# A change to a kernel

A Trainium2 kernel in raw Bass. Each change is traced through the code before it is run; then its result is given, and at the end why.

## The inputs

From the reference program:

~~~python
D_MODEL = 1024
BATCH = 1
SEQ = 128
DEPTH = 2
DEC_BATCH = 1
DEC_SEQ = 1024
PAST_LEN = 128
GRID_W = 64
N_HEADS = 8
N_KV_HEADS = 2
HEAD_DIM = 64
ATTN_WIDTH = N_HEADS * HEAD_DIM
KV_WIDTH = N_KV_HEADS * HEAD_DIM
POOL_WIDTH = D_MODEL - ATTN_WIDTH
POOL_WINDOWS = (2, 4, 8, 16)
N_POOL_GROUPS = len(POOL_WINDOWS)
POOL_GROUP = POOL_WIDTH // N_POOL_GROUPS
FOURIER_WIDTH = D_MODEL // 4
N_FOURIER_GROUPS = 4
FOURIER_GROUP = FOURIER_WIDTH // N_FOURIER_GROUPS
CONV_WIDTH = D_MODEL - FOURIER_WIDTH
CONV_K = 3
D_FF = 2816
FFN_CONV_K = 3
ROPE_THETA = 10000.0
Q_BLOCK = 128
LN_EPS = 1e-6
RMS_EPS = 1e-6
N_EVEN = (DEPTH + 1) // 2
N_ODD = DEPTH // 2
N_ATTN_LAYERS = N_EVEN
IN_EVEN = ATTN_WIDTH + 2 * KV_WIDTH + POOL_WIDTH
IN_ODD = 3 * CONV_WIDTH + FOURIER_WIDTH
DEEPNORM_ALPHA = (2 * DEPTH) ** 0.25
DEEPNORM_BETA = (8 * DEPTH) ** -0.25
kernel_name = 'hybrid_diffusion_prefix_trunk_step'
_drawn_inputs = setup_inputs
def setup_inputs(seed: int = 0) -> dict:
    key = jax.random.key(seed)
    ks = iter(jax.random.split(key, 32))
    def nrm(shape, scale):
        return jax.random.normal(next(ks), shape, jnp.float32) * scale
    D = D_MODEL
    return {
        'x_prompt': nrm((BATCH, SEQ, D), 1.0),
        'x_sample': nrm((DEC_BATCH, DEC_SEQ, D), 1.0),
        'cache_k': nrm((DEC_BATCH, N_ATTN_LAYERS, PAST_LEN, N_KV_HEADS, HEAD_DIM), 1.0),
        'cache_v': nrm((DEC_BATCH, N_ATTN_LAYERS, PAST_LEN, N_KV_HEADS, HEAD_DIM), 1.0),
        'c': nrm((DEC_BATCH, D), 1.0),
        'c_ctx': nrm((D,), 1.0),
        'w_ada': nrm((DEPTH, D, 6 * D), D ** -0.5),
        'b_ada': nrm((DEPTH, 6 * D), 0.02),
        'w_in_even': nrm((N_EVEN, D, IN_EVEN), D ** -0.5),
        'q_norm_g': 1.0 + nrm((N_EVEN, HEAD_DIM), 0.02),
        'k_norm_g': 1.0 + nrm((N_EVEN, HEAD_DIM), 0.02),
        'w_pool': nrm((N_EVEN, N_POOL_GROUPS, POOL_GROUP, POOL_GROUP), POOL_GROUP ** -0.5),
        'pool_scale': 1.0 + nrm((N_EVEN, POOL_WIDTH), 0.02),
        'w_in_odd': nrm((N_ODD, D, IN_ODD), D ** -0.5),
        'conv_w': nrm((N_ODD, CONV_K, CONV_WIDTH), CONV_K ** -0.5),
        'conv_b': nrm((N_ODD, CONV_WIDTH), 0.02),
        'w_out': nrm((DEPTH, D, D), D ** -0.5 * DEEPNORM_BETA),
        'w_up': nrm((DEPTH, D, 2 * D_FF), D ** -0.5),
        'ffn_conv_w': nrm((DEPTH, FFN_CONV_K, D_FF), FFN_CONV_K ** -0.5),
        'ffn_conv_b': nrm((DEPTH, D_FF), 0.02),
        'w_down': nrm((DEPTH, D_FF, D), D_FF ** -0.5 * DEEPNORM_BETA),
        'ln_g': 1.0 + nrm((DEPTH, 2, D), 0.02),
        'ln_b': nrm((DEPTH, 2, D), 0.02),
    }
def setup_inputs(seed=0):
    import zlib
    import numpy as np
    out = dict(_drawn_inputs(seed))
    spreads = {}
    factors = {'cache_k': 8.0,
     'cache_v': 8.0,
     'q_norm_g': 8.0,
     'pool_scale': 25.532,
     'conv_b': 8.0,
     'ffn_conv_b': 8.0}
    for name, (base, spread) in spreads.items():
        noise = np.random.default_rng([zlib.crc32(name.encode()), seed]).standard_normal(out[name].shape)
        drawn = base * np.exp(spread * noise) if base else spread * noise
        out[name] = __import__('jax').numpy.asarray(drawn.astype(out[name].dtype))
    for name, factor in factors.items():
        out[name] = (out[name] * factor).astype(out[name].dtype)
    return out
~~~

## The kernel

This version passes the check below. Parts that the changes do not touch are left out, as marked.

~~~python
from contextlib import ExitStack
import numpy as np
import concourse.bass as bass
from concourse import mybir
F32 = mybir.dt.float32
F32R = mybir.dt.float32r
ALU = mybir.AluOpType
ACT = mybir.ActivationFunctionType
AX_X = mybir.AxisListType.X
P = 128
D = 1024
KD = D // P
CTX, LAT, PAST = 128, 1024, 128
TOK = CTX + LAT
NT = TOK // P
NQ = LAT // P
CH = 384
NCH = TOK // CH
HD, NH, NKV = 64, 8, 2
G = NH // NKV
# ... lines 21 to 23 left out
NPG = 4
# ... lines 25 to 35 left out
PIECES = [[(0, CTX, 1), (CTX, CH - CTX, CTX + 2)]] + [[(c * CH, CH, c * CH + 2)] for c in range(1, NCH)]
PPW = TOK + 24
# ... lines 38 to 43 stand in the diff
D_OUT0 = D_WPOOL + 1
D_DOWN0 = D_OUT0 + 4
# ... lines 46 to 51 left out
ADA_SLOTS = 6
# ... lines 53 to 63 left out
C_ID, C_EDGE, C_SELC, C_SELB, C_EPS, NCON = 0, 128, 192, 194, 450, 452
# ... lines 65 to 98 left out
def build(nc, t):
    ctx = ExitStack()
    with ctx:
        base = (nc.sbuf_base + 31) // 32 * 32
        REG = 8 * 2 * TOK * 4
        off_a, off_b = base, base + REG
        off_c = base + 2 * REG
        def at(name, shape, dt, off):
            return nc.alloc_sbuf_tensor_at(name, shape, dt, offset=off)
# ... lines 108 to 118 left out
        act_b = at("act_b", [P, KD, 2, TOK], F32R, off_b)
# ... lines 120 to 125 left out
        small = fixed("small", [P, 64])
# ... lines 127 to 131 left out
        off_s = end[0]
        dw = at("dw", [P, 2, 2, D], F32R, off_s)
        ident = con[:, C_ID:C_ID + P]
# ... lines 135 to 140 left out
        ada_w = [at(f"ada_w{i}", [P, ADA_SLOTS, 2, 512], F32, o) for i, o in enumerate((off_b, off_a + 45056))]
        ada_row = at("ada_row", [P, 3, 512], F32, off_s + 28672)
# ... lines 143 to 174 stand in the diff
        gb_mid = [at(f"gbm{l}", [P, 2, D], F32, o + 65536) for l, o in enumerate((off_a, off_b))]
        gb_end = [at(f"gbe{l}", [P, 2, D], F32, o + 36864) for l, o in enumerate((off_a, off_b))]
# ... lines 177 to 189 left out
        ps = ctx.enter_context(nc.psum_tensor("ps", [P, 8, 512], F32))
        sems = {}
        def sem(name):
            sems[name] = ctx.enter_context(nc.semaphore(name))
            return sems[name]
# ... lines 195 to 205 left out
        brow_mm, cols_done = sem("brow_mm"), sem("cols_done")
# ... lines 207 to 209 left out
        out_ld, out_hi, out_lo = sem("out_ld"), sem("out_hi"), sem("out_lo")
        out_done, out_evac = sem("out_done"), sem("out_evac")
        stat1, sd1, rs1, norm1, x1_rdy = (sem(x) for x in ("stat1", "sd1", "rs1", "norm1", "x1_rdy"))
        stat2, sd2, rs2, z_rdy = (sem(x) for x in ("stat2", "sd2", "rs2", "z_rdy"))
        zt_done, mod_done, act_hi, act_rdy = (sem(x) for x in ("zt_done", "mod_done", "act_hi", "act_rdy"))
        v_step, g_step = sem("v_step"), sem("g_step")
        pp_zero, pool_done = sem("pp_zero"), sem("pool_done")
        g_ld, past_ld = sem("g_ld"), sem("past_ld")
        rope_ld = [sem(f"rope_ld{i}") for i in range(2)]
# ... lines 219 to 229 stand in the diff
        down_done, down_added = sem("down_done"), sem("down_added")
        fi_hi, fc_done, fc_hi, fc_lo, pos_hi, pos_lo = (sem(x) for x in (
            "fi_hi", "fc_done", "fc_hi", "fc_lo", "pos_hi", "pos_lo"))
        ch_rdy, cp_rdy, cm_rdy, cm_hi, cm_lo = (sem(x) for x in ("ch_rdy", "cp_rdy", "cm_rdy", "cm_hi", "cm_lo"))
# ... lines 234 to 240 stand in the diff
        def dram_rows(ap, tile):
            return ap[bass.ds(tile * P, P), :]
        def u_source(n, f=None):
# ... lines 244 to 250 left out
            return w.rearrange("(k p) n -> p k n", p=P)[:, :, bass.ds(col, P)]
# ... lines 252 to 257 stand in the diff
        class Step:
            def __init__(self, base, i=None):
                self.base, self.i = base, i
# ... lines 261 to 268 left out
            def first(self, lag):
                return self.i is None and self.base == lag
        def ln_steps(eng, step, loop=lambda i: None):
            for s in range(3):
                step(Step(s))
            with eng.Fori(0, 2) as i:
                loop(i)
                for s in range(3, 6):
                    step(Step(s, i))
# ... lines 278 to 347 stand in the diff
        @block.sync
# ... lines 349 to 405 left out
                def step(tile, slot, used):
                    if i1 is not None:
                        sp.wait_ge(x1_rdy, tile + (NT * i1 + 1))
                        sp.dma_start(dram_rows(dst, tile), ln_y[:, slot, :]).then_inc(x_st[slot], 16)
                    if used is not None:
                        if i4 is not None:
                            sp.wait_ge(z_rdy, tile + (NT * i4 + 1))
                        if i1 is not None:
                            sp.wait_ge(x_st[slot], used * 16 + 48 * i1)
                        load(tile + 3, slot)
# ... lines 416 to 465 left out
                def __init__(self, l, u0, d0):
                    self.l, self.u0, self.d0 = l, u0, d0
# ... lines 468 to 530 left out
        def _(gp):
            for s, v in CREDITS:
                gp.sem_inc(s, v)
            gp.memset(pp[:], 0.0).then_inc(pp_zero, 1)
            chained = [0]
            def chain(ins):
                chained[0] += 1
                ins.then_inc(g_step, 1)
# ... lines 539 to 544 stand in the diff
                while width < w:
                    h = width // 2
                    cur, nxt = bufs[i % 2], bufs[(i + 1) % 2]
                    first, last = first + h, last - h
# ... lines 549 to 555 left out
                for j, (start, n) in enumerate(((8, CTX), (CTX + 16, LAT))):
                    chain(gp.tensor_scalar(nxt[:, start:start + n], cur[:, start:start + n], 1.0 / w, 0.0, ALU.mult, ALU.add))
                    o = gp.tensor_tensor(pp[:, g, start:start + n], nxt[:, start:start + n], pp[:, g, start:start + n], ALU.subtract)
                    if g == NPG - 1 and j == 1:
# ... lines 560 to 573 stand in the diff
                    gp.tensor_tensor(wo[0][:, k, 1, :], out_raw[0][:, n, :], wo[0][:, k, 0, :].bitcast(F32), ALU.subtract).then_inc(out_lo, 1)
            def ln_affine(kind):
                i1 = LN[kind]["i1"]
                gb = (gb_mid if kind.startswith("mid") else gb_end)[0 if kind.endswith("0") else 1]
                gp.wait_ge(gb_ld, 32 * (i1 + 1))
                def step(s):
                    if s.live(0):
                        gp.wait_ge(norm1, s.tile(0) + (NT * i1 + 1))
                        y = ln_y[:, s.slot(0), :]
                        gp.tensor_tensor(y, y, gb[:, 0, :], ALU.mult).then_inc(g_mul, 1)
                        gp.wait_ge(g_mul, s.tile(0) + (NT * i1 + 1))
                        gp.tensor_tensor(y, y, gb[:, 1, :], ALU.add).then_inc(x1_rdy, 1)
# ... lines 586 to 606 left out
        def _(act):
            def copy(o, i):
                return act.activation(o, i, ACT.Copy)
# ... lines 610 to 705 left out
            def heads(ap):
                return ap.rearrange("p (h d) -> p h d", d=HD)
            def k_round(src):
                copy(k4[:, :, 0, :].bitcast(F32R), src).then_inc(k_hi, 1)
            def kt_evac(idx, kb, bank):
                act.wait_ge(kt_tr, idx + 1)
                copy(kt[:, :, bass.ds(kb * P, P)], ps[:, 4 + bank, 0:256].rearrange("p (v t) -> p v t", v=2)).then_inc(kt_ev, 1)
            def qkv_tile(tile, par2, ctx_tile):
                qb, vb = 2 * par2, 2 * par2 + 1
                act.wait_ge(qkv_done, tile + 1)
                if not ctx_tile:
                    act.wait_ge(k_rdy, tile)
                act.activation(sq[:, 0:NH, :], heads(ps[:, qb, :]), ACT.Square)
                act.activation(sq[:, NH:, :], heads(ps[:, vb, 0:P]), ACT.Square).then_inc(sq_done, 1)
# ... lines 720 to 726 stand in the diff
                if ctx_tile:
                    k_round(heads(kv_out[:, 0, :]))
# ... lines 729 to 735 stand in the diff
                    kt_evac(tile + 1, tile - 1, 1 - par2)
            qkv_tile(0, 0, True)
            with act.Fori(0, NQ // 2) as i:
                for j in range(2):
# ... lines 740 to 807 stand in the diff
                for start, u0, n in ((8, 0, CTX), (CTX + 16, CTX, LAT)):
                    o = copy(ph[:, g, 0, u0:u0 + n], pp[:, g, start:start + n])
                o.then_inc(ph_hi, 1)
            def wo_hi(l, k, d0):
                if k in OUT_EXTRA and l == 0:
                    return
                if k in OUT_EXTRA:
                    act.wait_ge(out_ld, 64 * 2)
                    copy(wo[l][:, k, 0, :], out_raw[l][:, k - OUT_EXTRA[0], :]).then_inc(out_hi, 1)
# ... lines 817 to 833 left out
                def __init__(self, l, u0, d0):
                    self.l, self.u0, self.d0 = l, u0, d0
# ... lines 836 to 925 left out
        def _(v):
            class Chain:
                def __init__(self):
                    self.n, self.i, self.per, self.start = 0, None, 0, 0
# ... lines 930 to 939 left out
            def lo(dst, src, hi):
                return v.tensor_tensor(dst, src, hi.bitcast(F32), ALU.subtract)
            def heads(ap):
                return ap.rearrange("p (h d) -> p h d", d=HD)
# ... lines 944 to 1029 left out
            def qkv_tile(tile, par2, ctx_tile, half=None):
                qb, vb = 2 * par2, 2 * par2 + 1
                v.wait_ge(sq_done, tile + 1)
                v.tensor_reduce(small[:, 20:30], sq[:], AX_X, ALU.add).then_inc(ss_done, 1)
                v.wait_ge(qsd, tile + 1)
                chain(v.reciprocal(small[:, 44:54], small[:, 32:42]))
                v.tensor_tensor(xn[:, 0:NH, :], heads(ps[:, qb, :]), small[:, 44:52].unsqueeze(2).broadcast_to([P, NH, HD]), ALU.mult)
# ... lines 1037 to 1051 stand in the diff
                slot = 1 - par2
                v.wait_ge(rope_ld[slot], half * 16 + 16)
# ... lines 1054 to 1061 left out
                v.tensor_tensor(xk[:], rope_a[:, NH:, :], rope_b[:, NH:, :], ALU.add).then_inc(k_rdy, 1)
# ... lines 1063 to 1067 left out
                for j in range(2):
                    qkv_tile(i * 2 + (j + 1), 1 - j, False, i)
# ... lines 1070 to 1130 stand in the diff
                    o = lo(ph[:, g, 1, u0:u0 + n], pp[:, g, start:start + n], ph[:, g, 0, u0:u0 + n])
                o.then_inc(ph_lo, 1)
            def wo_lo(l, k, d0):
                if k in OUT_EXTRA and l == 1:
                    v.wait_ge(out_hi, 4 + k - OUT_EXTRA[0] + 1)
                    lo(wo[l][:, k, 1, :], out_raw[l][:, k - OUT_EXTRA[0], :], wo[l][:, k, 0, :]).then_inc(out_lo, 1)
# ... lines 1137 to 1163 left out
                def __init__(self, l, u0, d0):
                    self.l, self.u0, self.d0 = l, u0, d0
# ... lines 1166 to 1281 left out
        def _(pe):
# ... lines 1283 to 1381 left out
            def qkv(tile):
# ... lines 1383 to 1385 left out
                for k in range(KD):
                    for a, w in PASSES:
# ... lines 1388 to 1390 left out
                        mm = pe.matmul(ps[:, 2 * par2 + 1, 0:256], x, wkv[:, k, w, :], start=st, stop=sp_)
                mm.then_inc(qkv_done, 1)
            def turn_keys(idx):
# ... lines 1394 to 1396 left out
                for kv in range(NKV):
                    mm = pe.transpose(ps[:, 4 + idx % 2, kv * P:(kv + 1) * P], k4[:, kv, :, :].rearrange("p a d -> p (a d)"), ident)
                mm.then_inc(kt_tr, 1)
# ... lines 1400 to 1403 left out
            for tile in range(2, NT):
# ... lines 1405 to 1467 stand in the diff
                if g >= 2:
                    pe.wait_ge(mix_ev, g - 1)
                for c in range(NCH):
                    for w, a in PASSES:
                        mm = pe.matmul(ps[:, 3 * (g % 2) + c, 0:CH], wp[:, w, g, :], ph[:, g, a, c * CH:(c + 1) * CH],
                                       start=(w, a) == (0, 0), stop=(w, a) == (1, 0))
                mm.then_inc(mix_done, 1)
# ... lines 1475 to 1484 left out
                def first(c):
                    pe.wait_ge(act_rdy, NT * (2 * l + 1) + 3 * (c + 1))
                    up_chunk(0, l, u0, 0, 0, c)
# ... lines 1488 to 1599 left out
~~~

## The check

Each version is built for the chip and then run in the instruction-level simulator with its race detector on. The run must end, and the outputs must be finite and agree with the reference within bounds. A version can fail by a data race, a semaphore race, a deadlock, NaN or inf, wrong values, a read of memory that it has not written, or a refusal by the build. The simulator fills memory that was never written with NaN and refuses most reads of bytes that still belong to an earlier tile. The race detector takes semaphore waits and drains, with what follows from them, as order. Queue order serves between TensorE's matmuls and transposes, except in the row-tile case below; on another engine it does not order a compute instruction's write after an earlier compute instruction's read, whatever the distance. It also counts as data races, when nothing orders them, two engines on one PSUM bank and 32-partition quadrant, reads included; two matmuls from different row tiles of one tiling mode into one bank and quadrant; and two Pool instructions in which different Q7 cores both read or both write the same 16 partitions, the cores being counted from each operand's start partition. A wait on an engine's compute instruction covers its earlier compute instructions. Most reads of SBUF or PSUM bytes last written under another tensor's name are refused, padding included.

## Change 1, to the kernel above

~~~diff
--- before.py
+++ after.py
@@ -38,6 +38,8 @@
 PPIECES = [[(0, CTX, 8), (CTX, CH - CTX, CTX + 16)]] + [[(c * CH, CH, c * CH + 16)] for c in range(1, NCH)]
 NKEY = LAT + PAST + CTX
 LKB = (LAT + PAST) // P
+TRI = 3
+NGR = 2 * (NQ + 1)
 U_POOL, U_FFN0, U_FOUR, U_CONV, U_FFN1 = 0, 4, 4 + 4 * NG, 6 + 4 * NG, 24 + 4 * NG
 D_QKV = 0
 D_WPOOL = D_QKV + KD + KD // 2
@@ -143,32 +145,37 @@
         bias_row = [at(f"bias_row{i}", [P, D], F32, off_s + 20480 + 4096 * i) for i in range(2)]
         prow = at("prow", [P, 4, P], F32, off_a)
         kt = at("kt", [P, NKV, NKEY], F32R, off_s)
-        vhl = at("vhl", [P, NKEY // P, NKV, 2, HD], F32R, off_s + 10240)
-        q_ctx = at("q_ctx", [P, NH, HD], F32, off_s + 20480)
-        k4 = at("k4", [P, NKV, 2, HD], F32, off_s + 22528)
-        xn = at("xn", [P, NH + NKV, HD], F32, off_s + 23552)
-        rope_a = at("rope_a", [P, NH + NKV, HD], F32, off_s + 26112)
-        rope_b = at("rope_b", [P, NH + NKV, HD], F32, off_s + 28672)
-        sq = at("sq", [P, NH + NKV, HD], F32, off_s + 31232)
-        rope_t = at("rope_t", [P, 2, 2, HD], F32, off_s + 33792)
-        kv_out = at("kv_out", [P, 2, P], F32, off_s + 34816)
-        kv_past = at("kv_past", [P, 2, P], F32, off_s + 35840)
-        g_row = at("g_row", [P, 2, HD], F32, off_s + 36864)
-        pool_t2 = at("pool_t2", [P, PPW], F32, off_s + 37376)
+        vv = at("vv", [P, NKEY // P, 2, 3, HD], F32R, off_s + 10240)
+        off_q = off_s + 25600
+        q_ctx = at("q_ctx", [P, NH, HD], F32, off_q)
+        rope_a = at("rope_a", [P, NH + NKV, HD], F32, off_q + 2048)
+        rope_b = at("rope_b", [P, NH + NKV, HD], F32, off_q + 4608)
+        sq = at("sq", [P, NH + NKV, HD], F32, off_q + 7168)
+        rope_t = at("rope_t", [P, 2, 2, HD], F32, off_q + 9728)
+        kv_out = at("kv_out", [P, 2, P], F32, off_q + 10752)
+        kv_past = at("kv_past", [P, 2, P], F32, off_q + 11776)
+        g_row = at("g_row", [P, 2, HD], F32, off_q + 12800)
+        pool_t2 = at("pool_t2", [P, PPW], F32, off_q + 13312)
+        q_two = at("q_two", [P, 2, G, 2, HD], F32, off_q + 6144)
+        xn = at("xn", [P, NH + NKV, HD], F32, off_b + 32768)
+        k4 = at("k4", [P, NKV, 2, HD], F32, off_b + 35328)
         pool_t1 = at("pool_t1", [P, PPW], F32, off_raw_u)
-        xk = at("xk", [P, NKV, HD], F32, off_s + 42112)
-        wp = at("wp", [P, 2, NPG, P], F32R, off_s + 24576)
-        mf = at("mf", [P, TOK], F32, off_s + 28672)
+        xk = at("xk", [P, NKV, HD], F32, off_b + 36352)
+        wp = at("wp", [P, 2, NPG, P], F32R, off_q + 2048)
+        mf = at("mf", [P, TOK], F32, off_q + 6144)
         wq = at("wq", [P, KD, 2, AW], F32R, off_b)
         wkv = at("wkv", [P, KD, 2, 2 * NKV * HD], F32R, off_uw)
         pp = at("pp", [P, NPG, PPW], F32, off_b + 36864)
         q_lat = at("q_lat", [P, NQ, AW], F32, off_b + 36864 + 18816)
-        pt = at("pt", [P, 2, LKB, G, P], F32R, off_a)
-        prob = at("prob", [P, 4, LAT + PAST], F32, off_a + 36864)
-        qs = at("qs", [P, G, 2, 2, HD], F32, off_a + 55296)
-        qt = at("qt", [P, 2, G, 2, P], F32R, off_a + 59392)
-        o_t = at("o_t", [P, G, P], F32, off_a + 67584)
-        o_f = at("o_f", [P, 2, P], F32, off_a + 69632)
+        p_exp = at("p_exp", [P, 2, TRI, G * P], F32, off_a)
+        p_top = at("p_top", [P, 3, TRI, G * P], F32R, off_a + 12288)
+        p_low = at("p_low", [P, 3, TRI, G * P], F32R, off_a + 30720)
+        q_top = at("q_top", [P, 2, G * P], F32R, off_a + 49152)
+        q_low = at("q_low", [P, 2, G * P], F32R, off_a + 53248)
+        kt_m = at("kt_m", [P, NKV, NKEY], F32R, off_a + 57344)
+        o_sums = at("o_sums", [P, G * P], F32, off_a + 67584)
+        o_inv = at("o_inv", [P, G * P], F32, off_a + 69632)
+        o_f = at("o_f", [P, 2, P], F32, off_a + 71680)
         ph = at("ph", [P, NPG, 2, TOK], F32R, off_a + 36864)
         out_raw = [at(f"out_raw{l}", [P, len(OUT_EXTRA), D], F32, o) for l, o in enumerate((off_uw, off_s))]
         wo = [at(f"wo{l}", [P, KD, 2, D], F32R, o) for l, o in enumerate((off_a, off_b))]
@@ -219,11 +226,11 @@
         qkv_done, qkv_free = sem("qkv_done"), sem("qkv_free")
         sq_done, ss_done, qsd, k_rdy, k_hi, k_lo = (sem(x) for x in ("sq_done", "ss_done", "qsd", "k_rdy", "k_hi", "k_lo"))
         kt_tr, kt_ev, v_hi, v_out, kv_st = (sem(x) for x in ("kt_tr", "kt_ev", "v_hi", "v_out", "kv_st"))
-        qs_hi, qs_lo, qt_tr = (sem(x) for x in ("qs_hi", "qs_lo", "qt_tr"))
-        s_done, mx_done, exp_done, rinv_done, p_rdy = (sem(x) for x in ("s_done", "mx_done", "exp_done", "rinv_done", "p_rdy"))
-        tr_done, th_hi = sem("tr_done"), sem("th_hi")
-        t_free = [sem(f"t_free{i}") for i in range(2)]
-        pv_done, o_cp, o_sum, m_hi, m_att = (sem(x) for x in ("pv_done", "o_cp", "o_sum", "m_hi", "m_att"))
+        v_one, km_rdy = sem("v_one"), sem("km_rdy")
+        q_dup, q_tr, q_hi, q_lo = sem("q_dup"), sem("q_tr"), sem("q_hi"), sem("q_lo")
+        s_done, mx_done, mx_tr, mx_row = sem("s_done"), sem("mx_done"), sem("mx_tr"), sem("mx_row")
+        st_done, exp_done, p_hi, p_lo, pv_done = (sem(x) for x in ("st_done", "exp_done", "p_hi", "p_lo", "pv_done"))
+        sum_cp, inv_done, o_mul, m_hi, m_att = (sem(x) for x in ("sum_cp", "inv_done", "o_mul", "m_hi", "m_att"))
         ph_hi, ph_lo, mix_done, mix_ev, mix_hi, mix_lo = (sem(x) for x in ("ph_hi", "ph_lo", "mix_done", "mix_ev", "mix_hi", "mix_lo"))
         pads, acc_zero = sem("pads"), sem("acc_zero")
         conv_done, silu_done, h_mul, h_hi, h_rdy = (sem(x) for x in ("conv_done", "silu_done", "h_mul", "h_hi", "h_rdy"))
@@ -234,7 +241,7 @@
         g_mul = sem("g_mul")
         CREDITS = [(u_split, 2), (up_done, 6), (bank_free[0], 3), (bank_free[1], 3), (d_split, 2), (d_used, 2),
                    (ada_used, ADA_SLOTS), (ada_bank, 3), (ada_st[0], 16), (ada_st[1], 16), (ada_st[2], 16), (conv_done, 1), (silu_done, 1), (h_mul, 3),
-                   (down_added, 2), (cp_rdy, 3), (cm_rdy, 3), (t_free[0], 1), (t_free[1], 1)]
+                   (down_added, 2), (cp_rdy, 3), (cm_rdy, 3)]
         xs = t["xs"]
         ada = t["ada"]
         w_conv = t["w_in_odd"][0].rearrange("(k p) n -> p k n", p=P)
@@ -252,6 +259,8 @@
         LN = {"in": dict(ph=0, i1=None, i4=0, im=None), "mid0": dict(ph=1, i1=0, i4=1, im=0),
               "end0": dict(ph=2, i1=1, i4=2, im=None), "mid1": dict(ph=3, i1=2, i4=3, im=1),
               "end1": dict(ph=4, i1=3, i4=None, im=None)}
+        def v_half(kb, a):
+            return vv[:, bass.ds(kb, 1), a, 0:3:2, :].rearrange("p b v d -> p (b v) d")
         def ada_stored(eng, n):
             for s in range(3):
                 eng.wait_ge(ada_st[s], 16 + 16 * len(range(s, n, 3)))
@@ -278,70 +287,28 @@
             loop(None)
             for s in range(9, 11):
                 step(Step(s))
-        class QTile:
-            def __init__(self, q, first=False, last=False):
-                self.q, self.first, self.last, self.ctx = q, first, last, q is None
-                self.middle = not (self.ctx or first)
-                self.steps = range(2, 11 if last else 10) if self.middle else range(-1, 11 if self.ctx else 10)
-                self.rounds = 1 if self.ctx else 3
+        class Group:
+            def __init__(self, g):
+                self.g, self.kv, self.ctx, self.q = g, g % 2, g < 2, g // 2 - 1
                 self.nk = 1 if self.ctx else LKB
-                self.head0 = 0 if self.ctx else q * NH + NH
-                self.unit0 = 0 if self.ctx else q * 2 + 2
-                self.round0 = 0 if self.ctx else q * (3 * NH) + NH
                 self.key0 = LAT + PAST if self.ctx else 0
-                order = [] if self.middle else [("q", 0, 0), ("q", 0, 1)]
-                for s in self.steps:
-                    if self.output(s) is not None:
-                        order.append(("o", self.output(s), 0))
-                    if has_trans(s):
-                        order += [("t", s - 2, r) for r in range(self.rounds)]
-                    if self.turns(s):
-                        order += [("q", (s - 1) // 4 + 1, r) for r in range(2)]
-                self.uses = {u: n for n, u in enumerate(order)}
-                if self.ctx:
-                    self.base, self.grow = 0, 0
-                elif first:
-                    self.base, self.grow = len(QTile(None).uses), 0
-                else:
-                    before, per = len(QTile(None).uses) + len(QTile(0, first=True).uses), 4 + 3 * NH + 2
-                    assert per % 2 == 0 and (last or len(self.uses) == per)
-                    self.base, self.grow = before - per, q * (per // 2)
-            def output(self, s):
-                return {6: 0, 10: 1}.get(s, -1 if s == 2 and self.middle else None)
-            def turns(self, s):
-                return s in (1, 5, 9) and not (s > 1 and (self.ctx or self.last))
-            def splits(self, s):
-                return s in (0, 4, 8) and not (s > 0 and (self.ctx or self.last))
-            def at(self, use):
-                if self.middle and use[:2] == ("q", 1):
-                    return self.base - 2 + use[2]
-                return self.base + self.uses[use]
-            def bank(self, use):
-                return self.at(use) % 2
-            def wait_bank(self, eng, use):
-                n = self.at(use)
-                eng.wait_ge(t_free[n % 2], self.grow + (n // 2 + 1))
-            def wait_evac(self, eng, use, back=0):
-                n = self.at(use) - back
-                eng.wait_ge(t_free[n % 2], self.grow + (n // 2 + 2))
-        def att_steps(eng, step, first):
-            for tile in (QTile(None), QTile(0, first=True)):
-                first(tile)
-                for s in tile.steps:
-                    step(tile, s)
-            with eng.Fori(1, NQ - 1) as q:
-                tile = QTile(q)
-                for s in tile.steps:
-                    step(tile, s)
-            tile = QTile(NQ - 1, last=True)
-            for s in tile.steps:
-                step(tile, s)
-        def has_score(tile, s):
-            return s + 1 < NH or not (tile.ctx or tile.last)
-        def has_exp(tile, s):
-            return s >= 0 and (s < NH or not (tile.ctx or tile.last))
-        def has_trans(s):
-            return 0 <= s - 2 < NH
+                self.sizes = [1] if self.ctx else [TRI] * (LKB // TRI)
+                self.s0 = g if self.ctx else 2 + (g - 2) * (LKB // TRI)
+                self.last = len(self.sizes) - 1
+                self.slot = g % 2
+                self.bank = 6 + g % 2
+                self.token = 0 if self.ctx else self.q + 1
+                self.out = slice(HD * self.kv, HD * self.kv + HD)
+                self.sum = slice(HD - HD * self.kv, P - HD * self.kv)
+            def turn(self, t):
+                return self.s0 + t
+            def blocks(self, t):
+                return range(TRI * t, TRI * t + self.sizes[t])
+            def queries(self, h):
+                return q_two[:, self.slot, h, :, :].rearrange("p b d -> p (b d)")
+            def peak(self, h):
+                c = self.slot * G + h
+                return small[:, c:c + 1]
         def conv_unit(i, e):
             return i * 6 + (U_CONV + e), i * 3 + (U_CONV // 2 + e // 2), e % 2
         block = ctx.enter_context(nc.Block())
@@ -539,6 +506,10 @@
                 gp.wait_ge(g_step, chained[0])
             gp.wait_ge(bank_free[0], 3 + 6)
             gp.wait_ge(bank_free[1], 3 + 6)
+            gp.wait_ge(brow_mm, 6)
+            for a in range(2):
+                o = gp.memset(vv[:, :, a, 1, :].bitcast(F32), 1.0 - a)
+            o.then_inc(v_one, 1)
             for g, w in enumerate(WINDOWS):
                 bufs, i, width, first, last = (pool_t1, pool_t2), 0, 2, 1, PPW
                 chain(gp.tensor_tensor(bufs[0][:, 1:PPW], pp[:, g, 0:PPW - 1], pp[:, g, 1:PPW], ALU.add))
@@ -560,14 +531,30 @@
                         o.then_inc(pool_done, 1)
                     else:
                         chain(o)
-            def step(tile, s):
-                if has_exp(tile, s):
-                    h = s
-                    i = tile.head0 + h
-                    gp.wait_ge(rinv_done, i + 1)
-                    sl = prob[:, h % 4, 0:tile.nk * P]
-                    gp.tensor_tensor(sl, sl, small[:, 16 + h % 4:17 + h % 4].broadcast_to([P, tile.nk * P]), ALU.mult).then_inc(p_rdy, 1)
-            att_steps(gp, step, lambda tile: None)
+            gp.wait_ge(qkv_done, NT)
+            gp.memset(kt_m[HD:P, :, :].rearrange("p v n -> p (v n)").bitcast(F32), 1.0 / HD).then_inc(km_rdy, 1)
+            def q_twice(n):
+                g = Group(n)
+                if n >= 2:
+                    gp.wait_ge(q_tr, n - 1)
+                if g.ctx:
+                    q = q_ctx[:, g.kv * G:(g.kv + 1) * G, :]
+                else:
+                    q = q_lat[:, g.q, g.kv * G * HD:(g.kv + 1) * G * HD].rearrange("p (h d) -> p h d", h=G)
+                for b in range(2):
+                    o = gp.tensor_copy(q_two[:, g.slot, :, b, :], q)
+                o.then_inc(q_dup, 1)
+            gp.wait_ge(k_rdy, NT)
+            gp.wait_ge(k_lo, NT + 1)
+            q_twice(0)
+            for n in range(NGR):
+                g = Group(n)
+                if n + 1 < NGR:
+                    q_twice(n + 1)
+                for t in range(g.last + 1):
+                    s, nb = g.turn(t), g.sizes[t]
+                    gp.wait_ge(p_hi, s + 1)
+                    gp.tensor_tensor(p_low[:, s % 3, 0:nb, :], p_exp[:, s % 2, 0:nb, :], p_top[:, s % 3, 0:nb, :].bitcast(F32), ALU.subtract).then_inc(p_lo, 1)
             def out_split():
                 for n, k in enumerate(OUT_EXTRA):
                     gp.wait_ge(out_hi, n + 1)
@@ -720,7 +707,7 @@
                 if ctx_tile:
                     copy(kv_out[:, 1, :], ps[:, vb, P:2 * P]).then_inc(v_out, 1)
                 kb = LKB if ctx_tile else tile - 1
-                copy(vhl[:, bass.ds(kb, 1), :, 0, :].rearrange("p a v d -> p (a v) d"), heads(ps[:, vb, P:2 * P])).then_inc(v_hi, 1)
+                copy(v_half(kb, 0), heads(ps[:, vb, P:2 * P])).then_inc(v_hi, 1)
                 act.wait_ge(ss_done, tile + 1)
                 act.activation(small[:, 32:42], small[:, 20:30], ACT.Sqrt, bias=eps, scale=1.0 / HD).then_inc(qsd, 1)
                 act.wait_ge(k_rdy, tile + 1)
@@ -729,7 +716,7 @@
                     kt_evac(0, LKB, 0)
                     act.wait_ge(past_ld, 32)
                     k_round(heads(kv_past[:, 0, :]))
-                    copy(vhl[:, LKB - 1, :, 0, :], heads(kv_past[:, 1, :])).then_inc(v_hi, 1)
+                    copy(v_half(LKB - 1, 0), heads(kv_past[:, 1, :])).then_inc(v_hi, 1)
                     kt_evac(1, LKB - 1, 1)
                 else:
                     k_round(xk[:])
@@ -740,68 +727,62 @@
                     qkv_tile(i * 2 + (j + 1), 1 - j, False)
             act.wait_ge(k_lo, NT + 1)
             d_hi_at(D_WPOOL % 2, D_WPOOL // 2 + 1, wp[:, 0, :, :].rearrange("p g d -> p (g d)"), NPG * P)
-            def qs_round(tile, j):
-                if not (tile.ctx and j == 0):
-                    act.wait_ge(qt_tr, tile.unit0 + j)
-                kv = j % 2
-                if tile.ctx:
-                    src = q_ctx[:, kv * G:(kv + 1) * G, :]
-                else:
-                    src = q_lat[:, bass.ds(tile.q + j // 2, 1), kv * 256:(kv + 1) * 256].rearrange("p a (h d) -> p (a h) d", h=G)
-                copy(qs[:, :, 0, 0, :].bitcast(F32R), src)
-                copy(qs[:, :, 0, 1, :].bitcast(F32R), src).then_inc(qs_hi, 1)
-            def qt_evac(tile, j):
-                act.wait_ge(qt_tr, tile.unit0 + (j + 1))
-                for r in range(2):
-                    bank = tile.bank(("q", j, r))
-                    copy(qt[:, j % 2, 2 * r:2 * r + 2, :, :].rearrange("p h a t -> p (h a t)"), ps[:, 6 + bank, :]).then_inc(t_free[bank], 1)
-            def first(tile):
-                if tile.ctx:
-                    act.wait_ge(qkv_free, NT)
-                qs_round(tile, 0)
-                qt_evac(tile, 0)
-            def step(tile, s):
-                def round_turned(r):
-                    h, nb = s - 2, min(3, tile.nk)
-                    act.wait_ge(tr_done, tile.round0 + (tile.rounds * h + r + 1))
-                    copy(pt[:, 0, 3 * r:3 * r + nb, h % 4, :], ps[:, 6 + tile.bank(("t", h, r)), 0:nb * P].rearrange("p (b t) -> p b t", b=nb)).then_inc(th_hi, 1)
-                def exponentials(h):
-                    act.wait_ge(mx_done, tile.head0 + (h + 1))
-                    if tile.ctx:
-                        if h >= 4:
-                            act.wait_ge(tr_done, h - 3)
-                    elif tile.first and h < 4:
-                        act.wait_ge(tr_done, NH + h - 3)
-                    else:
-                        act.wait_ge(tr_done, tile.round0 + 3 * (h - 3))
-                    nb, nw = (3, CH) if tile.nk > 1 else (1, P)
-                    b0 = 3 * (h % 2)
-                    act.activation(prob[:, h % 4, 0:nb * nw].rearrange("p (b n) -> p b n", b=nb), ps[:, b0:b0 + nb, 0:nw],
-                                   ACT.Exp, bias=small[:, h % 4:h % 4 + 1], scale=1.0, accum_out=small[:, 8 + h % 4:9 + h % 4]).then_inc(exp_done, 1)
-                j = tile.output(s)
-                if j is not None and has_exp(tile, s):
-                    exponentials(s)
-                if j is not None:
-                    un = tile.unit0 + j
-                    act.wait_ge(pv_done, un + 1)
-                    copy(o_t[0:HD, :, :], ps[HD:P, 6 + tile.bank(("o", j, 0)), :].rearrange("p (h t) -> p h t", h=G)).then_inc(o_cp, 1)
-                rounds = range(tile.rounds) if has_trans(s) else ()
-                for r in rounds[:2]:
-                    round_turned(r)
-                if j is None and has_exp(tile, s):
-                    exponentials(s)
-                for r in rounds[2:]:
-                    round_turned(r)
-                if tile.turns(s):
-                    qt_evac(tile, (s - 1) // 4 + 1)
-                if j is not None:
-                    act.wait_ge(o_sum, un + 1)
-                    tile.wait_evac(act, ("o", j, 0))
-                    tk = 0 if tile.ctx else tile.q if j < 0 else tile.q + 1
-                    copy(act_b[:, 2 * (j % 2):2 * (j % 2) + 2, 0, bass.ds(tk * P, P)], o_f[:]).then_inc(m_hi, 1)
-                if tile.splits(s):
-                    qs_round(tile, s // 4 + 1)
-            att_steps(act, step, first)
+            def q_round(n):
+                g = Group(n)
+                if n >= 2:
+                    back = Group(n - 2)
+                    act.wait_ge(st_done, back.turn(back.last) + 1)
+                act.wait_ge(q_tr, n + 1)
+                copy(q_top[:, g.slot, :], ps[:, 0, :]).then_inc(q_hi, 1)
+            def peaks(n):
+                g = Group(n)
+                act.wait_ge(mx_tr, n + 1)
+                copy(q_low[HD:P, g.slot, :], ps[HD:P, 1, :]).then_inc(mx_row, 1)
+            def exponentials(n, t):
+                g = Group(n)
+                s, nb = g.turn(t), g.sizes[t]
+                act.wait_ge(st_done, s + 1)
+                if s >= 2:
+                    act.wait_ge(p_lo, s - 1)
+                act.activation(p_exp[:, s % 2, 0:nb, :], ps[:, 3:3 + nb, :], ACT.Exp).then_inc(exp_done, 1)
+            def p_round(n, t):
+                g = Group(n)
+                s, nb = g.turn(t), g.sizes[t]
+                if s >= 3:
+                    act.wait_ge(pv_done, s - 2)
+                act.wait_ge(exp_done, s + 1)
+                copy(p_top[:, s % 3, 0:nb, :], p_exp[:, s % 2, 0:nb, :]).then_inc(p_hi, 1)
+            def sums(n):
+                g = Group(n)
+                act.wait_ge(pv_done, g.turn(g.last) + 1)
+                if n:
+                    act.wait_ge(inv_done, n)
+                copy(o_sums[g.out, :], ps[g.sum, g.bank, :]).then_inc(sum_cp, 1)
+            def o_round(n):
+                g = Group(n)
+                act.wait_ge(o_mul, n + 1)
+                copy(act_b[:, 2 * g.kv:2 * g.kv + 2, 0, g.token * P:(g.token + 1) * P], o_f[:]).then_inc(m_hi, 1)
+            act.wait_ge(qkv_free, NT)
+            q_round(0)
+            peaks(0)
+            for n in range(NGR):
+                more, last = n + 1 < NGR, Group(n).last
+                exponentials(n, 0)
+                if n >= 2:
+                    o_round(n - 2)
+                if more:
+                    q_round(n + 1)
+                p_round(n, 0)
+                if n:
+                    sums(n - 1)
+                for t in range(1, last + 1):
+                    exponentials(n, t)
+                    p_round(n, t)
+                if more:
+                    peaks(n + 1)
+            o_round(NGR - 2)
+            sums(NGR - 1)
+            o_round(NGR - 1)
             act.wait_ge(pool_done, 1)
             act.wait_ge(m_att, 2 + 2 * NQ)
             for g in range(NPG):
@@ -1037,15 +1018,14 @@
                 chain(v.tensor_tensor(xn[:, NH:, :], heads(ps[:, vb, 0:P]), small[:, 52:54].unsqueeze(2).broadcast_to([P, NKV, HD]), ALU.mult))
                 kb = LKB if ctx_tile else tile - 1
                 v.wait_ge(v_hi, 1 if ctx_tile else tile + 2)
-                lo(vhl[:, bass.ds(kb, 1), :, 1, :].rearrange("p a v d -> p (a v) d"), heads(ps[:, vb, P:2 * P]),
-                   vhl[:, bass.ds(kb, 1), :, 0, :].rearrange("p a v d -> p (a v) d")).then_inc(qkv_free, 1)
+                lo(v_half(kb, 1), heads(ps[:, vb, P:2 * P]), v_half(kb, 0)).then_inc(qkv_free, 1)
                 if ctx_tile:
                     v.tensor_tensor(q_ctx[:], xn[:, 0:NH, :], gains(0, NH), ALU.mult)
                     v.tensor_tensor(heads(kv_out[:, 0, :]), xn[:, NH:, :], gains(1, NKV), ALU.mult).then_inc(k_rdy, 1)
                     k_lo_of(0, heads(kv_out[:, 0, :]))
                     k_lo_of(1, heads(kv_past[:, 0, :]))
                     v.wait_ge(v_hi, 2)
-                    chain(lo(vhl[:, LKB - 1, :, 1, :], heads(kv_past[:, 1, :]), vhl[:, LKB - 1, :, 0, :]))
+                    chain(lo(v_half(LKB - 1, 1), heads(kv_past[:, 1, :]), v_half(LKB - 1, 0)))
                     return
                 v.tensor_tensor(xn[:, 0:NH, :], xn[:, 0:NH, :], gains(0, NH), ALU.mult)
                 chain(v.tensor_tensor(xn[:, NH:, :], xn[:, NH:, :], gains(1, NKV), ALU.mult))
@@ -1070,61 +1050,50 @@
             chain.leave(NQ // 2)
             flat = "p g d -> p (g d)"
             d_lo_at(D_WPOOL, D_WPOOL % 2, wp[:, 1, :, :].rearrange(flat), wp[:, 0, :, :].rearrange(flat), NPG * P)
-            def qs_split(tile, j):
-                v.wait_ge(qs_hi, tile.unit0 + (j + 1))
-                kv = j % 2
-                if tile.ctx:
-                    src = q_ctx[:, kv * G:(kv + 1) * G, :]
-                else:
-                    src = q_lat[:, bass.ds(tile.q + j // 2, 1), kv * 256:(kv + 1) * 256].rearrange("p a (h d) -> p (a h) d", h=G)
-                lo(qs[:, :, 1, 0, :].bitcast(F32R), src, qs[:, :, 0, 0, :])
-                lo(qs[:, :, 1, 1, :].bitcast(F32R), src, qs[:, :, 0, 1, :]).then_inc(qs_lo, 1)
-            def step(tile, s):
-                def split_turned(r):
-                    h, nb = s - 2, min(3, tile.nk)
-                    bank = tile.bank(("t", h, r))
-                    v.wait_ge(th_hi, tile.round0 + (tile.rounds * h + r + 1))
-                    lo(pt[:, 1, 3 * r:3 * r + nb, h % 4, :], ps[:, 6 + bank, 0:nb * P].rearrange("p (b t) -> p b t", b=nb),
-                       pt[:, 0, 3 * r:3 * r + nb, h % 4, :]).then_inc(t_free[bank], 1)
-                def inverse_sum():
-                    v.wait_ge(exp_done, tile.head0 + (s + 1))
-                    v.reciprocal(small[:, 16 + s % 4:17 + s % 4], small[:, 8 + s % 4:9 + s % 4]).then_inc(rinv_done, 1)
-                def maximum(h):
-                    nb, nw = (3, CH) if tile.nk > 1 else (1, P)
-                    b0 = 3 * (h % 2)
-                    v.wait_ge(s_done, tile.head0 + (h + 1))
-                    v.tensor_reduce(small[:, h % 4:h % 4 + 1], ps[:, b0:b0 + nb, 0:nw], mybir.AxisListType.XY, ALU.max, negate=True).then_inc(mx_done, 1)
-                j = tile.output(s)
-                if j is not None:
-                    if has_exp(tile, s):
-                        inverse_sum()
-                    if has_score(tile, s):
-                        maximum(s + 1)
-                    un, bank = tile.unit0 + j, tile.bank(("o", j, 0))
-                    v.wait_ge(o_cp, un + 1)
-                    for odd, done in ((0, o_sum), (1, t_free[bank])):
-                        v.tensor_tensor(o_f[HD * odd:HD * odd + HD, :, :],
-                                        ps[0:HD, 6 + bank, :].rearrange("p (a h t) -> p a h t", h=2, t=P)[:, :, odd, :],
-                                        o_t[0:HD, :, :].rearrange("p (a h) t -> p a h t", h=2)[:, :, odd, :], ALU.add).then_inc(done, 1)
-                rounds = range(tile.rounds) if has_trans(s) else ()
-                for r in rounds[:1]:
-                    split_turned(r)
-                if j is None and has_score(tile, s):
-                    maximum(s + 1)
-                for r in rounds[1:2]:
-                    split_turned(r)
-                if j is None and has_exp(tile, s):
-                    inverse_sum()
-                for r in rounds[2:]:
-                    split_turned(r)
-                if j is not None:
-                    v.wait_ge(m_hi, un + 1)
-                    tk = 0 if tile.ctx else tile.q if j < 0 else tile.q + 1
-                    blocks = slice(2 * (j % 2), 2 * (j % 2) + 2)
-                    lo(act_b[:, blocks, 1, bass.ds(tk * P, P)], o_f[:], act_b[:, blocks, 0, bass.ds(tk * P, P)]).then_inc(m_att, 1)
-                if tile.splits(s):
-                    qs_split(tile, s // 4 + 1)
-            att_steps(v, step, lambda tile: qs_split(tile, 0))
+            def q_split(n):
+                g = Group(n)
+                v.wait_ge(q_hi, n + 1)
+                lo(q_low[0:HD, g.slot, :], ps[0:HD, 0, :], q_top[0:HD, g.slot, :]).then_inc(q_lo, 1)
+            def maximum(n, h):
+                g = Group(n)
+                nb, nw = (1, P) if g.ctx else (NCH, CH)
+                if n >= 2 and h == 0:
+                    v.wait_ge(mx_tr, n - 1)
+                v.wait_ge(s_done, G * n + h + 1)
+                v.tensor_reduce(g.peak(h), ps[:, 0:nb, 0:nw], mybir.AxisListType.XY, ALU.max, negate=True).then_inc(mx_done, 1)
+            def o_scale(n):
+                g = Group(n)
+                v.wait_ge(sum_cp, n + 1)
+                v.reciprocal(o_inv[g.out, :], o_sums[g.out, :]).then_inc(inv_done, 1)
+                v.wait_ge(inv_done, n + 1)
+                for odd in range(2):
+                    o = v.tensor_tensor(o_f[HD * odd:HD * odd + HD, :, :],
+                                        ps[g.out, g.bank, :].rearrange("p (a h t) -> p a h t", h=2, t=P)[:, :, odd, :],
+                                        o_inv[g.out, :].rearrange("p (a h t) -> p a h t", h=2, t=P)[:, :, odd, :], ALU.mult)
+                o.then_inc(o_mul, 1)
+            def o_split(n):
+                g = Group(n)
+                v.wait_ge(m_hi, n + 1)
+                blocks, cols_ = slice(2 * g.kv, 2 * g.kv + 2), slice(g.token * P, (g.token + 1) * P)
+                lo(act_b[:, blocks, 1, cols_], o_f[:], act_b[:, blocks, 0, cols_]).then_inc(m_att, 1)
+            def first_peaks(n):
+                q_split(n)
+                for h in range(G):
+                    maximum(n, h)
+            v.wait_ge(qkv_done, NT)
+            v.wait_ge(kt_ev, NT + 1)
+            v.tensor_copy(kt_m[0:HD, :, :], kt[0:HD, :, :]).then_inc(km_rdy, 1)
+            first_peaks(0)
+            for n in range(NGR):
+                if n >= 2:
+                    o_split(n - 2)
+                if n + 1 < NGR:
+                    first_peaks(n + 1)
+                if n:
+                    o_scale(n - 1)
+            o_split(NGR - 2)
+            o_scale(NGR - 1)
+            o_split(NGR - 1)
             for g in range(NPG):
                 v.wait_ge(ph_hi, g + 1)
                 for start, u0, n in ((8, 0, CTX), (CTX + 16, CTX, LAT)):
@@ -1405,63 +1374,103 @@
                 qkv(tile)
                 turn_keys(tile)
             turn_keys(NT)
-            def turn_queries(tile, j):
-                pe.wait_ge(qs_lo, tile.unit0 + (j + 1))
-                for r in range(2):
-                    use = ("q", j, r)
-                    tile.wait_bank(pe, use)
-                    for h in range(2):
-                        for a in range(2):
-                            mm = pe.transpose(ps[:, 6 + tile.bank(use), (2 * h + a) * P:(2 * h + a + 1) * P],
-                                              qs[:, 2 * r + h, a, :, :].rearrange("p b d -> p (b d)"), ident)
-                mm.then_inc(qt_tr, 1)
-            def first(tile):
-                if tile.ctx:
-                    pe.wait_ge(qkv_free, NT)
-                    pe.wait_ge(kt_ev, NT + 1)
-                turn_queries(tile, 0)
-            def step(tile, s):
-                if has_score(tile, s):
-                    h = s + 1
-                    j = h // 4
-                    if h % 4 == 0:
-                        for r in range(2):
-                            tile.wait_evac(pe, ("q", j, r))
-                    if tile.ctx:
-                        if h >= 2:
-                            pe.wait_ge(exp_done, h - 1)
-                    else:
-                        pe.wait_ge(exp_done, tile.head0 + (h - 1))
-                    for c in range(3 if tile.nk > 1 else 1):
-                        nw = CH if tile.nk > 1 else P
-                        k0 = tile.key0 + c * CH
-                        for a in range(2):
-                            mm = pe.matmul(ps[:, 3 * (h % 2) + c, 0:nw], qt[:, j % 2, h % 4, a, :], kt[:, j % 2, k0:k0 + nw],
-                                           start=a == 0, stop=a == 1)
-                    mm.then_inc(s_done, 1)
-                j = tile.output(s)
-                if j is not None:
-                    use = ("o", j, 0)
-                    tile.wait_bank(pe, use)
-                    tile.wait_evac(pe, use, back=1)
+            def turn_queries(n):
+                g = Group(n)
+                pe.wait_ge(q_dup, n + 1)
+                if n:
+                    pe.wait_ge(mx_done, G * n)
+                for h in range(G):
+                    mm = pe.transpose(ps[:, 0, h * P:(h + 1) * P], g.queries(h), ident)
+                mm.then_inc(q_tr, 1)
+            def peak_scores(n, h):
+                g = Group(n)
+                if h == 0:
+                    pe.wait_ge(q_lo, n + 1)
+                    if n:
+                        pe.wait_ge(mx_row, n)
+                else:
+                    pe.wait_ge(mx_done, G * n + h)
+                nb, nw = (1, P) if g.ctx else (NCH, CH)
+                for c in range(nb):
+                    mm = pe.matmul(ps[:, c, 0:nw], q_top[:, g.slot, h * P:(h + 1) * P], kt[:, g.kv, g.key0 + c * nw:g.key0 + (c + 1) * nw],
+                                   start=True, stop=True)
+                mm.then_inc(s_done, 1)
+            def turn_peaks(n):
+                g = Group(n)
+                pe.wait_ge(mx_done, G * (n + 1))
+                for h in range(G):
+                    mm = pe.transpose(ps[:, 1, h * P:(h + 1) * P], g.peak(h).broadcast_to([P, P]), ident)
+                mm.then_inc(mx_tr, 1)
+            def scores(n, t):
+                g = Group(n)
+                s = g.turn(t)
+                if t == 0:
+                    pe.wait_ge(q_lo, n + 1)
+                    pe.wait_ge(mx_row, n + 1)
+                if s:
+                    pe.wait_ge(exp_done, s)
+                for b, kb in enumerate(g.blocks(t)):
+                    k0 = g.key0 + kb * P
+                    pe.matmul(ps[:, 3 + b, :], kt[:, g.kv, k0:k0 + P], q_top[:, g.slot, :], start=True, stop=False)
+                    mm = pe.matmul(ps[:, 3 + b, :], kt_m[:, g.kv, k0:k0 + P], q_low[:, g.slot, :], start=False, stop=True)
+                mm.then_inc(st_done, 1)
+            def v_cols(g, kb, a):
+                return vv[:, g.key0 // P + kb, a, g.kv:g.kv + 2, :].rearrange("p c d -> p (c d)")
+            def weigh_high(n, t):
+                g = Group(n)
+                s = g.turn(t)
+                if t == 0 and n >= 2:
+                    pe.wait_ge(o_mul, n - 1)
+                pe.wait_ge(p_hi, s + 1)
+                for b, kb in enumerate(g.blocks(t)):
                     for a in range(2):
-                        for kb in range(tile.nk):
-                            mm = pe.matmul(ps[:, 6 + tile.bank(use), :], vhl[:, tile.key0 // P + kb, j % 2, :, :].rearrange("p a d -> p (a d)"),
-                                           pt[:, a, kb, :, :].rearrange("p h t -> p (h t)"),
-                                           start=(a, kb) == (0, 0), stop=(a, kb) == (1, tile.nk - 1))
-                    mm.then_inc(pv_done, 1)
-                if has_trans(s):
-                    h = s - 2
-                    pe.wait_ge(p_rdy, tile.head0 + (h + 1))
-                    for r in range(tile.rounds):
-                        use = ("t", h, r)
-                        tile.wait_bank(pe, use)
-                        for b in range(min(3, tile.nk)):
-                            mm = pe.transpose(ps[:, 6 + tile.bank(use), b * P:(b + 1) * P], prob[:, h % 4, (3 * r + b) * P:(3 * r + b + 1) * P], ident)
-                        mm.then_inc(tr_done, 1)
-                if tile.turns(s):
-                    turn_queries(tile, (s - 1) // 4 + 1)
-            att_steps(pe, step, first)
+                        pe.matmul(ps[:, g.bank, :], v_cols(g, kb, a), p_top[:, s % 3, b, :], start=(t, b, a) == (0, 0, 0), stop=False)
+            def weigh_low(n, t):
+                g = Group(n)
+                s = g.turn(t)
+                pe.wait_ge(p_lo, s + 1)
+                for b, kb in enumerate(g.blocks(t)):
+                    mm = pe.matmul(ps[:, g.bank, :], v_cols(g, kb, 0), p_low[:, s % 3, b, :], start=False, stop=t == g.last and b == g.sizes[t] - 1)
+                mm.then_inc(pv_done, 1)
+            pe.wait_ge(qkv_free, NT)
+            pe.wait_ge(kt_ev, NT + 1)
+            turn_queries(0)
+            for h in range(G):
+                peak_scores(0, h)
+            turn_peaks(0)
+            pe.wait_ge(km_rdy, 2)
+            pe.wait_ge(v_one, 1)
+            for n in range(NGR):
+                more, full = n + 1 < NGR, not Group(n).ctx
+                scores(n, 0)
+                if more:
+                    turn_queries(n + 1)
+                if n:
+                    weigh_high(n - 1, Group(n - 1).last)
+                    weigh_low(n - 1, Group(n - 1).last)
+                if more:
+                    peak_scores(n + 1, 0)
+                if full:
+                    scores(n, 1)
+                if more:
+                    peak_scores(n + 1, 1)
+                if full:
+                    weigh_high(n, 0)
+                    weigh_low(n, 0)
+                if more:
+                    peak_scores(n + 1, 2)
+                if full:
+                    scores(n, 2)
+                if more:
+                    peak_scores(n + 1, 3)
+                if full:
+                    weigh_high(n, 1)
+                if more:
+                    turn_peaks(n + 1)
+                if full:
+                    weigh_low(n, 1)
+            weigh_high(NGR - 1, Group(NGR - 1).last)
+            weigh_low(NGR - 1, Group(NGR - 1).last)
             pe.wait_ge(d_split, D_WPOOL + 3)
             for g in range(NPG):
                 pe.wait_ge(ph_lo, g + 1)
~~~

### Trace

1. Hunks in order.
- Constants `TRI = 3`, `NGR = 18`.
- SBUF layout: `vv` replaces `vhl`; `off_q = off_s + 25600`; new `q_two`, `p_exp`, `p_top`, `p_low`, `q_top`, `q_low`, `kt_m`, `o_sums`, `o_inv`; `xn`, `k4`, `xk` move to `off_b`; `wp`, `mf` move.
- New semaphores; `t_free` and its credits removed.
- `v_half`; `Group` replaces `QTile`.
- Pool: memsets of `vv` and `kt_m[HD:P]`, `q_twice`, the `p_low` subtraction.
- ACT, DVE: V halves through `v_half`; new attention schedules.
- PE: banks 0 to 2 for query turns, peak scores, peak turns; 3 to 5 for scores; 6, 7 for outputs.

2. Layout. `vv` is 10·2·3·64·4 = 15360 bytes and ends at `off_q`. In `off_b`, `wq` ends at 32768, `xn` at 35328, `k4` at 36352, `xk` at 36864, where `pp` starts. In `off_a`, `o_f` ends at 72704, under `REG` = 73728. `pool_t2` ends at 25600+13312+4704 = 43616; the old end was 42624. The remaining total cannot be formed: those lines are left out.

3. `wp` covers `off_q`+2048..6144, over `rope_a` and part of `rope_b`. Its writer follows `act.wait_ge(k_lo, NT + 1)`, as printed. `q_two` covers 6144..10240: the tail of `rope_b`, `sq`, half of `rope_t`. Pool waits on `k_rdy` 9 and `k_lo` 10 before `q_twice(0)`. The ninth `k_rdy` comes from the last rope sum on DVE, after its `sq` reduce, which waited `sq_done`. The same wait covers the DVE writes of `q_ctx`. `q_ctx` at 0..2048 lies clear of `wp`.

4. Memsets. `vv[:, :, a, 1, :]` lies over `bias_row` (20480 onward); Pool waits `brow_mm` 6, whose increments are left out. `ada_row` begins at 28672, beyond `vv`. The two memsets write disjoint columns on partitions 0 to 127. Both `kt_m` writers wait `qkv_done` 9; PE waits `km_rdy` 2 and `v_one` 1 before `scores(0, 0)`. `kt_m[HD:P]` starts at partition 64 and no neighbouring Pool instruction writes it.

5. Legality. Pool operands are all SBUF. DVE instructions take at most one PSUM input each. `lo(q_low[0:HD]...)` and `o_scale` have one SBUF tensor input. `copy(o_sums[g.out], ps[g.sum])` moves 64 partitions between starts 0 and 64. Score outputs are 512 fp32, one bank. Two forms are new: plain F32 SBUF sources written to F32R, and `g.peak(h).broadcast_to([P, P])`, a zero-step operand of a transpose. On the latter the Trainium skill does not say.

6. Bank 0, ACT against DVE. `q_round(n)` waits `q_tr` n+1; `q_split(n)` waits `q_hi` n+1; `peak_scores(n, 0)` waits `q_lo` n+1, so both readers are done. `turn_queries(n)` waits `mx_done` 4n, the last `maximum` of group n−1. Bank 1: `peaks(n)` waits `mx_tr` n+1; `peak_scores(n, 0)` waits `mx_row` n; `turn_peaks` waits `mx_done` 4(n+1). `maximum(n, 0)` waits `mx_tr` n−1 before reusing its `small` slot. All three banks are handed over by waits.

7. Turns: s = 0, 1 for groups 0, 1; group 2 has 2, 3, 4; group 17 has 47, 48, 49. `scores` waits `exp_done` s before overwriting banks 3 to 5. `exponentials` waits `p_lo` s−1, the Pool read of `p_exp` slot s%2, which followed `p_hi` s−1 and so covers the ACT read too. `p_round` waits `pv_done` s−2 for slot s%3; Pool's `p_low` write waits `p_hi` s+1 and inherits it. `pv_done` rises in order: group n−1's last turn, then (n,0), (n,1); 50 in all.

8. `q_top`/`q_low` slot reuse: `q_round(n)` waits `st_done` of group n−2's last turn; for n = 4 that is 5. `q_split` inherits it through `q_hi`, and `peaks(n)` follows on ACT after that wait. `q_twice(n)` waits `q_tr` n−1 for its slot.

9. Deadlock, trip n = 2. PE: `scores(2,0)` needs `mx_row` 3, issued at the end of ACT trip 1. `turn_queries(3)` needs `q_dup` 4, issued by Pool before it waits `p_hi` 3. `weigh_high(1,0)` needs `p_hi` 2, from trip 1. `peak_scores(3,0)` needs `q_lo` 4: ACT runs `exponentials(2,0)`, `o_round(0)` (`o_mul` 1, DVE trip 1, needing `sums(0)` of ACT trip 1 and `pv_done` 1), `q_round(3)`; DVE runs `o_split(0)`, `q_split(3)`. `weigh_high(2,0)` needs `o_mul` 1. Trip 3: `weigh_high(3,0)` needs `o_mul` 2, from `o_scale(1)`, after `maximum(3,3)` of trip 2. Trip n in general: `weigh_high(n,0)` needs `o_scale(n−2)` of DVE trip n−1, and `o_round(n−2)` needs the same. The tail resolves: `sums(17)` waits `pv_done` 50. No cycle appears.

10. Banks 6, 7: `sums(n)` waits the last `pv_done`; `o_scale` waits `sum_cp`; `weigh_high(n+2, 0)` waits `o_mul` n+1. `o_sums` reuse waits `inv_done` n; with alternating halves this suffices.

11. `o_inv` reuse. `reciprocal` of group n writes the half that the multiplies of n−2 read on DVE. Between them `o_split(n−2)` waits `m_hi` n−1, which followed `o_mul` n−1. Covered.

12. `o_f` reuse. `o_scale(n)` writes `o_f`; group n−1's readers are `o_round(n−1)` on ACT and `o_split(n−1)` on DVE. DVE order: `o_scale(n−1)`, `o_split(n−1)`, `first_peaks`, `o_scale(n)`. The `m_hi` n wait covers the ACT read. The DVE read in `o_split` increments only `m_att`, and nothing waits on `m_att` until the pooling stage. Is the same-queue write ordered after that read? In `o_scale(n)`, `v.wait_ge(inv_done, n + 1)` waits on the `reciprocal`, issued after `o_split(n−1)`; a wait on an engine's compute instruction covers its earlier compute instructions. This holds in the tail too: `o_split(16)`, `o_scale(17)`.

13. After attention. `ph` overlays `p_low`, `q_top`, `q_low`, `kt_m`, `o_sums`, `o_inv`, `o_f`; ACT waits `m_att` 18 = 2 + 2·8, matching 18 `o_split` calls, themselves readers of `o_f`, which follow every other reader. Mixing matmuls into banks 0 to 5 wait `ph_lo`, after that. Entry: PE waits `qkv_free` 9 and `kt_ev` 10, clearing banks 0 to 5. The first writes to `off_a` follow these through the chain.

14. Values. For kv 0 `v_cols` gives [V0 | ones], for kv 1 [ones | V1], matching `g.out` and `g.sum`; for a = 1 the middle column is 0. `k4` holds hi on rows 0 to 63 of `kt` and, by `k_lo_of` (left out), lo on 64 to 127. `q_top` holds the query twice, giving (Khi+Klo)·Qhi. The second matmul adds Khi·Qlo plus 64·(1/64)·(−max). Rounding of the peak cancels in the division. `ACT.Exp` has no scale, and the removed one used `scale=1.0`, so the scores keep their units. The head layout h = 2a + odd gives feature 256·kv + 64h + d. Every row of `q_low`, `kt_m` and `vv` is written under its own name before its read.

15. Accumulation: each score bank opens with `start=True`; banks 6, 7 open once per group and no other matmul enters them meanwhile.

16. Weighing. No printed line shows a race, cycle or wrong index. The riskiest access is the `o_f` rewrite after the DVE read, closed by `v.wait_ge(inv_done, n + 1)`. What stays open rests on unseen lines or the builder: the zero-step transpose operand, F32 memsets into tensors read as F32R, the `brow_mm` count and the space added in step 2. The forecast is a pass, with a build refusal the likeliest alternative.

Verdict before the run: it passes the check (chance of passing: 62 in 100).

### Result

The version failed with a data race.

~~~text
RaceCondition: Serialization hazard (Pool instruction with Q7 core 4 writing SBUF partitions 64-79 then Pool instruction with Q7 core 0 writing SBUF partitions 64-79): the earlier instruction is Pool instruction #50 and engine Pool is only synchronized with Pool instructions through #49 when the current instruction issues; two Q7 cores both reading, or both writing, the same 16 SBUF partitions at the same time can corrupt data and hang the Pool engine (seen on trn2 hardware). Make the Pool engine wait for the earlier instruction's completion before it issues the current one.
Earlier instruction:
I-1443 :  PL TensorTensor wait:S[g_step]>=41 out=[dt.float32@pp_93_set+3672:[[4704, 128], [1, 1024]]] in=[dt.float32@pool_t1_87_set+144:[[1176, 128], [1, 1024]], dt.float32@pp_93_set+3672:[[4704, 128], [1, 1024]]] op=AluOpType.subtract  update:S[pool_done]++1
Current instruction:
I-1445 :  PL Memset wait:S[qkv_done]>=9 out=[dt.float32@kt_m_100_set+163840:[[2560, 64], [1, 2560]]] mode=Const constant=1015021568  update:S[km_rdy]++1
~~~

## Trying a fix

Pool #50, the last `ALU.subtract` into `pp`, covers 128 partitions from 0, so core 4 writes 64-79. The `kt_m[HD:P, :, :]` memset starts at 64, so core 0 writes 64-79. Its only wait, `qkv_done` 9, comes from TensorE; #50 increments `pool_done`, on which Pool never waits. The added memset set this off. Step 4 looked for a neighbour writing `kt_m`, but the hazard counts partitions, not tensors. The same slip follows: `q_twice(0)` writes `q_two` from partition 0, core 4 again on 64-79, and its waits on `k_rdy` and `k_lo` do not cover the memset. Each crossing needs Pool to wait on its own earlier instruction: `pool_done` 1 before the memset, and `km_rdy` 2, which needs both increments, before `q_twice(0)`. A memset of all 128 partitions would collide with DVE's `kt_m[0:HD]` copy.

~~~diff
--- before.py
+++ after.py
@@ -533,4 +533,5 @@
                         chain(o)
             gp.wait_ge(qkv_done, NT)
+            gp.wait_ge(pool_done, 1)
             gp.memset(kt_m[HD:P, :, :].rearrange("p v n -> p (v n)").bitcast(F32), 1.0 / HD).then_inc(km_rdy, 1)
             def q_twice(n):
@@ -547,4 +548,5 @@
             gp.wait_ge(k_rdy, NT)
             gp.wait_ge(k_lo, NT + 1)
+            gp.wait_ge(km_rdy, 2)
             q_twice(0)
             for n in range(NGR):
~~~

`pool_done` 1 orders the `pp` subtract before the memset, and `km_rdy` 2 orders the memset before the first `q_two` copy; the later printed Pool instructions all start at partition 0. The DVE increment of `km_rdy` needs `qkv_done` 9 and `kt_ev` 10, neither of which needs `q_dup`, so no cycle appears. The remaining risk is a fault in the new attention schedule that this early stop hid, or a value slip on left-out lines. A pass is likelier. Chance of passing: 80 in 100.

The patched version passed the check.

The run confirms that both crossings are ordered; no run tested the second wait alone, and the patched version was not run on a chip. `km_rdy` 2 also waits for DVE's copy, which the core hazard does not need, giving up its overlap with `q_twice(0)`. "Pool never waits" and the forecast's cycle argument rest partly on left-out lines: that copy also follows `d_lo_at` on DVE, which the forecast omits.

## Why change 1 failed

The deciding rule comes from the check: cores are counted from each operand's start partition, and two cores may not write the same 16 partitions unordered, even in different tensors. Before the change the next Pool instruction, the `prob` multiply, also started at partition 0. The Trainium skill, "GPSIMD Engine Reference", agrees that consecutive Pool instructions are no barrier between cores. The message reports corruption and hangs on trn2.

The trace in hindsight. Step 4 reached the instruction and closed it wrongly: "`kt_m[HD:P]` starts at partition 64 and no neighbouring Pool instruction writes it." The following neighbour, `gp.tensor_copy(q_two...)`, was not compared either.

The printed code showed the fault. The subtraction before the memset is the only pooling subtraction that skips `chain(o)`, and the `qkv_done` wait between the two names TensorE.

Step 16, "No printed line shows a race", is therefore false. Step 5 wrongly calls F32 SBUF sources written to F32R new: `k_round(heads(kv_past[:, 0, :]))` already did that. Step 13 says of the `qkv_free` 9 and `kt_ev` 10 waits that "The first writes to `off_a` follow these through the chain", which is false for the `kt_m[HD:P]` memset: `kt_m` lies in `off_a`, and Pool waits there for `qkv_done` 9 alone, as step 4 had said. The patched version adds neither wait before the memset and passed, so that slip was not the fault.

The byte sums of steps 2 and 3 and the turn counts of steps 7 and 8 recount correctly. The forms that step 16 left open are unchanged in the patched version, so none of them fails the check.

To carry over. When a change brings together Pool instructions whose operands start at different partitions, compare the partitions that each Q7 core reads and writes, not the bytes. Where different cores both read or both write the same 16 partitions, look for a wait, before the later instruction is issued, that covers the completion of the earlier one. Check this on both sides of an added instruction.
